# A change to a kernel

A Trainium2 kernel in raw Bass. Each change is traced through the code before it is run; then its result is given, and at the end why.

## The inputs

From the reference program:

~~~python
D_MODEL = 1024
BATCH = 1
SEQ = 256
DEPTH = 2
MLA_HEADS = 6
MLA_Q_RANK = 384
MLA_KV_RANK = 256
MLA_NOPE = 64
MLA_ROPE = 32
MLA_QK = MLA_NOPE + MLA_ROPE
MLA_V = 64
DIFF_HEADS = 4
DIFF_QK = 64
DIFF_V = 2 * DIFF_QK
GQA_HEADS = 6
GQA_KV_HEADS = 2
GQA_GROUP = GQA_HEADS // GQA_KV_HEADS
GQA_DIM = 64
GRID_W = 64
Q_BLOCK = 128
ROPE_THETA = 10000.0
EPS = 1e-6
FFN_HIDDEN = -(-(8 * D_MODEL) // (3 * 256)) * 256
IN_SIZES = [
    MLA_Q_RANK, MLA_KV_RANK, MLA_ROPE,
    DIFF_HEADS * 2 * DIFF_QK, DIFF_HEADS * 2 * DIFF_QK, DIFF_HEADS * DIFF_V,
    GQA_HEADS * GQA_DIM, GQA_KV_HEADS * GQA_DIM, GQA_KV_HEADS * GQA_DIM,
]
IN_WIDTH = sum(IN_SIZES)
IN_OFFSETS = [int(v) for v in np.cumsum(IN_SIZES)[:-1]]
MIX_WIDTH = MLA_HEADS * MLA_V + DIFF_HEADS * DIFF_V + GQA_HEADS * GQA_DIM
HEAD_DIM = 64
NA_HEADS = 8
NA_WIDTH = NA_HEADS * HEAD_DIM
NA_KH_MAX = 8
NA_KW = 16
NA_QCOLS = 16
NA_KCOLS = NA_QCOLS + NA_KW
SW_HEADS = 8
SW_KV_HEADS = 2
SW_WINDOW = 128
def setup_inputs(seed=0):
    out = dict(first_inputs(seed))
    for name, value in second_inputs(seed + 1).items():
        if name != "x":
            out[name + "_2"] = value
    return out
def setup_inputs(seed=0):
    import zlib
    import numpy as np
    out = dict(_drawn_inputs(seed))
    spreads = {}
    factors = {'mla_q_norm': 8.0,
     'mla_kv_norm': 8.0,
     'mla_q_gain': 8.0,
     'mla_k_gain': 8.0,
     'diff_q_gain': 4.109,
     'diff_k_gain': 3.832,
     'diff_out_gain': 4.325,
     'gqa_q_gain': 8.0,
     'gqa_k_gain': 8.0,
     'ffn_norm': 3.022,
     'emb_ln_g_2': 7.748,
     'emb_ln_b_2': 7.743,
     'b_gate_2': 34.288,
     'na_rpb_2': 8.0,
     'sw_sink_2': 64.0}
    for name, (base, spread) in spreads.items():
        noise = np.random.default_rng([zlib.crc32(name.encode()), seed]).standard_normal(out[name].shape)
        drawn = base * np.exp(spread * noise) if base else spread * noise
        out[name] = __import__('jax').numpy.asarray(drawn.astype(out[name].dtype))
    for name, factor in factors.items():
        out[name] = (out[name] * factor).astype(out[name].dtype)
    return out
~~~

## The kernel

This version passes the check below. Parts that the changes do not touch are left out, as marked.

~~~python
import math
from contextlib import ExitStack
import numpy as np
import concourse.bass as bass
from concourse import mybir
F32 = mybir.dt.float32
F32R = mybir.dt.float32r
I32 = mybir.dt.int32
U32 = mybir.dt.uint32
ALU = mybir.AluOpType
ACT = mybir.ActivationFunctionType
AX = mybir.AxisListType
P = 128
S = 256
TB = S // P
D = 1024
KD = D // P
# ... lines 18 to 50 left out
NE = 8
FFE = 3584
# ... lines 53 to 55 left out
RAW = 8
SPLIT = 4
AHEAD = SPLIT - 1
PERIOD = RAW
FC = 256
# ... lines 61 to 70 left out
H_FF1 = FF1 // FC * 6
H_L1 = H_IN1 + H_UQ + H_UKV + H_O + H_FF1
H_MIX2 = sum(halves_of(w) for _, w in chunks_in2()) + 2 * (W_NA // P) + D // P
H_EXP = FFE // FC * 6
# ... lines 75 to 78 left out
H_DENSE = LAYERS * H_L1 + 2 * H_MIX2 + H_FF1
MOE_AT = H_DENSE
TOTAL = MOE_AT + NE * H_EXP
assert 2 * H_EXP % PERIOD == 0 and MOE_AT % 2 == 0 and TOTAL % 2 == 0
# ... lines 83 to 86 left out
def stream_order():
# ... lines 88 to 98 left out
    for x in range(1, NE):
        a = MOE_AT + x * H_EXP
# ... lines 101 to 126 left out
E_HH = E_SIL + TB * FC
E_S = E_HH + TB * FC
# ... lines 129 to 146 left out
class Count:
# ... lines 148 to 151 left out
    def enter(self, i, per):
        self.saved.append((self.base, self.n, per))
        self.base = self.base + (i * per + self.n)
        self.n = 0
    def leave(self, trips):
        base, n, per = self.saved.pop()
        assert self.n == per, (self.n, per)
        self.base, self.n = base, n + trips * per
# ... lines 160 to 162 left out
class Stream:
    def __init__(self):
        self.s, self.periods = 0, 0
    def half(self, d=0):
        s = self.s + d
        return s, self.periods
    def done(self, d=0):
        return self.periods * PERIOD + (self.s + d + 1)
def build(nc, A):
    ctx = ExitStack()
    with ctx:
# ... lines 174 to 180 left out
        X = sb("X", [P, TB, D])
# ... lines 182 to 192 left out
        ident = sb("ident", [P, P])
        colg = sb("colg", [P, LAYERS, CGW])
        bcol = sb("bcol", [P, N_GATE])
        rw = sb("rw", [P, KD, 2 * NE], F32R)
        flag = sb("flag", [P, 8], I32)
        idx = sb("idx", [P, TB, 8], U32)
        bank = [ctx.enter_context(nc.psum_tensor(f"bank{i}", [P, 512], F32)) for i in range(8)]
# ... lines 200 to 211 left out
        HH = arena[:, E_HH:E_S].rearrange("p (t n) -> p t n", t=TB)
        SE = arena[:, E_S:E_S + TB * P].rearrange("p (t n) -> p t n", t=TB)
# ... lines 214 to 226 left out
        hT_hi, hT_lo = x_hi[:, KD:KD + 2, :], x_lo[:, KD:KD + 2, :]
# ... lines 228 to 242 left out
        CW, POS = sm(2 * XW), sm(2 * XW)
        MSK = sm(16)
        oh0, oh1, tmp8 = sm(16), sm(16), sm(16)
        cntm = sm(8)
# ... lines 247 to 252 left out
        tri, ones = tab[:, 2 * D:2 * D + P], tab[:, 2 * D + P:2 * D + 2 * P]
        router = sb("router", [P, KD, NE])
# ... lines 255 to 266 left out
        route_in = sem("route_in")
# ... lines 268 to 318 left out
        route = sem("route")
        pos_full = sem("pos_full")
        plan_done = sem("plan_done")
        se_ready = sem("se_ready")
        xe_full = sem("xe_full")
        xe_hi = sem("xe_hi")
        xe_lo = sem("xe_lo")
# ... lines 326 to 329 left out
        def split_hi(e, st, d):
            s, n = st.half(d)
            slot = s % RAW
            e.wait_ge(raw_in[slot], (n + (s // PERIOD + 1)) * 16)
# ... lines 334 to 340 left out
        def lo_ready(s, n=0):
            if s in POOL_LO:
                return lo_pool, POOL_BEFORE[s] + 1
            return lo_done, n * PERIOD + (s + 1 - POOL_BEFORE[min(s, TOTAL)])
        class Eng:
            def __init__(self, e, kind):
# ... lines 347 to 358 left out
                self.ff = Count()
                self.ln = Count()
                self.chain = Count()
            def link(self, ins):
                ins.then_inc(dve_step, 1)
                self.chain.n += 1
                self.e.wait_ge(dve_step, self.chain.at())
# ... lines 366 to 386 left out
        def tp_stage(E, src, blocks, k0, gain=None, parts=1, banks=(4, 5, 6, 7), between=None):
            e = E.e
            E.pairs = (blocks + 1) // 2
            for b0 in range(0, blocks, 2):
# ... lines 391 to 394 left out
                if E.kind == "pe":
                    wait(e, tp_lo, E.tp.at(1 - len(banks)))
                    for b in range(nb):
                        for tb in range(TB):
                            i = e.transpose(pb[:, b * S + tb * P:b * S + (tb + 1) * P],
                                            src[:, tb, (b0 + b) * P:(b0 + b + 1) * P], ident[:, :])
# ... lines 401 to 434 left out
        def need_rs(E, n=None):
            E.e.wait_ge(rs_ready, E.rs.at() if n is None else n)
        def square_sums(E):
            if E.kind == "act":
                for tb in range(TB):
                    i = nc.scalar.activation(junk[:, tb, :], X[:, tb, :], ACT.Square, accum_out=ssx[:, tb:tb + 1])
                i.then_inc(sq_done, 1)
        def row_scale(E, eps):
            if E.kind == "pool":
                e = E.e
                e.wait_ge(sq_done, E.xr.at(1))
                e.tensor_scalar(msx, ssx, 1.0 / D, eps, ALU.mult, ALU.add).then_inc(msx_done, 1)
# ... lines 447 to 451 left out
        def norm_transposes(E, gain, banks, first=False):
            tp_stage(E, X, KD, 0, gain, parts=2, banks=banks, between=E.prologue if first else None)
            square_sums(E)
            row_scale(E, EPS)
        def gemm_cols(E, width, evac_act, evac_dve, fresh=False, aside=None, kn=KD, b=None):
# ... lines 457 to 465 left out
            for hx in range(nh):
                if fresh:
# ... lines 468 to 488 left out
        def gemm_rows(E, nh, k0, b0=0):
# ... lines 490 to 501 left out
        def scalar_rows(E, fn, b0=0):
# ... lines 503 to 522 left out
        def sums(E, at, n, d, y):
            E.link(E.e.tensor_reduce(ms[:, at:at + TB * n], y.rearrange("p (m d) -> p m d", d=d), AX.X, ALU.add))
        def mean(E, at, n, d, whole):
            a, b = (1.0, EPS * d) if whole else (1.0 / d, EPS)
            return E.e.tensor_scalar(ms[:, at:at + n], ms[:, at:at + n], a, b, ALU.mult, ALU.add)
# ... lines 528 to 540 left out
        def unit(E, bk, dst, srcs, w=P, scale=1.0, gains=None, lag=1):
# ... lines 542 to 546 left out
            if E.kind == "pe":
                wait(e, qk_lo, E.qk.at(1 - lag))
                for b, src in enumerate(srcs):
                    for tb in range(TB):
                        i = e.transpose(pb[:, b * S + tb * P:b * S + (tb + 1) * P], src(tb), ident[:, :])
# ... lines 552 to 572 left out
        def attention(E, maps, aside, act_copies=False, units=None, lag=1):
# ... lines 574 to 591 left out
            for step in range(M + lag + 1):
# ... lines 593 to 596 left out
                if m < M:
# ... lines 598 to 611 left out
                    if E.kind == "dve":
                        e.wait_ge(s_full, g + 1)
                        if "bias" in a:
                            a["bias_wait"](E)
                            wait(e, p_ready, g + 1 - 2)
                            for tb in range(TB):
                                i = e.tensor_tensor_reduce(SS[:, m % 2, tb, :], sbk[:, tb * S:(tb + 1) * S],
                                                           a["bias"][:, tb, :], 1.0, -3.0e38, ALU.add, ALU.max,
# ... lines 620 to 623 left out
                        else:
                            E.link(e.tensor_reduce(mx[:, sc2], sbk[:, :].rearrange("p (t n) -> p t n", t=TB),
                                                   AX.X, ALU.max))
# ... lines 627 to 645 left out
                if 0 <= m < M:
                    g = E.map.at(m)
                    tbk = bank[2]
                    if E.kind == "pe":
# ... lines 650 to 653 left out
                        for kb in range(TB):
                            for tb in range(TB):
                                i = e.transpose(tbk[:, kb * S + tb * P:kb * S + (tb + 1) * P],
                                                PP[:, m % 2, tb, kb * P:(kb + 1) * P], ident[:, :])
# ... lines 658 to 661 left out
                if 0 <= m < M:
# ... lines 663 to 678 left out
                    if E.kind == "dve":
                        if "sink" in a:
                            E.link(e.tensor_tensor(psum_[:, sc2], psum_[:, sc2], esink[:, sc2], ALU.add))
# ... lines 682 to 687 left out
                        if a.get("minus"):
                            tt = t3[:, 0:TB * w].rearrange("p (t n) -> p t n", t=TB)
                            E.link(e.tensor_tensor(tt, src, r, ALU.mult))
                            i = e.tensor_tensor(a["out"], a["out"], tt, ALU.add)
# ... lines 692 to 704 left out
        def add_to_x(E, alpha, banks):
            e = E.e
            if E.kind == "dve":
                for c in range(2):
                    for tb in range(TB):
                        x = X[:, tb, c * 512:(c + 1) * 512]
                        i = e.scalar_tensor_tensor(x, x, alpha, banks[2 * tb + c][:, :], ALU.mult, ALU.add)
# ... lines 712 to 717 left out
        def first_layer(E, l):
# ... lines 719 to 741 left out
            def rotate(part, c, f, at):
# ... lines 743 to 754 left out
                if part == 1 and c == C_DQ:
                    rows_made["diff"] = E.rs.at()
                    if E.kind == "dve":
                        E.link(crossed(E, x, 8, f, [(0, DQ)], z, 0))
                        E.link(e.tensor_tensor(x, x, over_heads(CT[:, :, f:f + DQ], 8), ALU.mult))
                        e.tensor_tensor(x, x, z, ALU.add).then_inc(qk_src, 1)
                    E.qks.n += 1
                if part == 1 and c == C_DK and E.kind == "dve":
                    E.link(turned(E, x, 8, f, [(0, DQ)], heads_view(t1, 8, 64), z, 0))
                    E.link(e.tensor_tensor(t1, t1, t2, ALU.add))
# ... lines 765 to 769 left out
            def latent_squares(part):
# ... lines 771 to 784 left out
                if part == 1:
                    if E.kind == "dve":
                        e.wait_ge(hs_done, E.hs.at())
                        e.tensor_scalar(ms[:, at_l:at_l + 4], ms[:, at_l:at_l + 4], 1.0, EPS, ALU.mult,
                                        ALU.add).then_inc(ms_ready, 1)
                    rsqrt(E, at_l, 4)
                    rows_made["latent"] = E.rs.at()
            def latent_blocks(which):
# ... lines 793 to 796 left out
                places = [(pair_of(b_cq), 0, 2), (pair_of(b_cq + 2, 1), 2, 1),
                          ((x_hi[:, KD:KD + nk, :], x_lo[:, KD:KD + nk, :]), nq, nk)]
                dst, j, n = places[which]
# ... lines 800 to 808 left out
            def gain_column():
                if E.kind == "pe":
                    e.wait_ge(tab_in, (l + 1) * 48)
                    e.wait_ge(qk_lo, E.qk.at())
                    e.transpose(bank[0][:, 0:P], rowv[:, R_OG:R_OG + DV], ident[:, :]).then_inc(og_full, 1)
# ... lines 814 to 816 left out
            def chunk(j, aside, b=None):
# ... lines 818 to 826 left out
                gemm_cols(E, n, scale_act, scale_dve, fresh=c == 0, aside=aside, b=b)
# ... lines 828 to 883 left out
            def tables(part):
# ... lines 885 to 889 left out
                if E.kind == "dve" and part == 2:
                    for j in range(2):
                        a = R_LAM + 2 * j * DQ
                        i = e.tensor_tensor_reduce(t1[:, 0:DQ], rowv[:, a:a + DQ], rowv[:, a + DQ:a + 2 * DQ], 1.0, 0.0,
                                                   ALU.mult, ALU.add, lamv[:, j:j + 1])
# ... lines 895 to 899 left out
                if E.kind == "dve" and part == 3:
                    e.wait_ge(lam_exp, l + 1)
                    E.link(e.tensor_tensor(nlam[:, :], lame[:, 1:2], lame[:, 0:1], ALU.subtract))
                    E.link(e.tensor_scalar(nlam[:, :], nlam[:, :], -lambda_init, None, ALU.add))
# ... lines 904 to 923 left out
            def latent_heads(step):
# ... lines 925 to 936 left out
                if step == 1:
                    if E.kind == "dve":
# ... lines 939 to 941 left out
                        for tb in range(TB):
                            E.link(e.tensor_tensor_reduce(z[:, 0:MROPE], kr[:, tb, 0], kr[:, tb, 0], 1.0, 0.0,
                                                          ALU.mult, ALU.add, ssk[:, tb:tb + 1]))
                        m = ms[:, at_mk:at_mk + nq_].rearrange("p (t h) -> p t h", t=TB)
                        E.link(e.tensor_tensor(m, m, ssk.unsqueeze(2).to_broadcast([P, TB, MH]), ALU.add))
# ... lines 947 to 951 left out
                if step == 2 and E.kind == "dve":
# ... lines 953 to 955 left out
                    E.link(e.tensor_tensor(q4[:, :, :, MNOPE:MQK], q4[:, :, :, MNOPE:MQK], zq, ALU.add))
                if step == 3 and E.kind == "dve":
# ... lines 958 to 962 left out
                    E.link(e.tensor_tensor(kr1, kr1, kr2, ALU.add))
# ... lines 964 to 975 left out
            def grouped(part, c, h, f, at):
# ... lines 977 to 989 left out
                if part == 1 and c == C_GQ:
                    rows_made["gqa"] = E.rs.at()
                    if E.kind == "dve":
                        E.link(crossed(E, x, h, f, turns, z, 0))
                        E.link(e.tensor_tensor(x, x, over_heads(CT[:, :, f:f + GD], h), ALU.mult))
                        e.tensor_tensor(x, x, z, ALU.add).then_inc(qk_src, 1)
                        drain_dve(E)
                    E.qks.n += 1
                if part == 1 and c == C_GK and E.kind == "dve":
                    E.link(turned(E, x, h, f, turns, heads_view(y, h, GD), z, 0))
                    E.link(e.tensor_tensor(heads_view(y, h, GD), heads_view(y, h, GD), z, ALU.add))
# ... lines 1001 to 1166 left out
                maps.append(dict(q=(b_gq + h % gg, kv * 64, kv * 64 + 64), k=(b_gq + gg, kv * 64, kv * 64 + 64),
                                 rows=rows(at_g + 2 * (h % gg) + kv, GH), rows_made=lambda: rows_made["gqa"],
                                 width=GD, ready=lambda: ready[MH],
                                 v=lambda kb, kv=kv: H[:, kb, C_GV + kv * GD:C_GV + (kv + 1) * GD],
                                 out=O[:, :, MH * MV + DH * DV + h * GD:MH * MV + DH * DV + (h + 1) * GD]))
            attention(E, maps, fill, act_copies=True, units=units, lag=2)
            out_unit(2, 9, 1, 0)
            out_half(9)
            if E.kind == "dve":
                e.wait_ge(w_used, E.st.done(-1))
            add_to_x(E, 1.0, bank[4:8])
            norm_transposes(E, colg[:, l, CG_FFN:CG_FFN + KD], (0, 1))
            if l + 1 < LAYERS:
                pool_tables(E, l + 1)
            else:
                pool_ln(E, 0)
            tail = ffn(E, FF1 // FC, TB, scaled=True)
            if l + 1 == LAYERS:
                return tail
            tail(False)
# ... lines 1187 to 1193 stand in the diff
                if enter is not None:
                    enter(True)
                E.st.s += nc_ * 6 - (4 if enter is not None else 0) - (4 if tbs == TB else 0)
                E.ff.n += nc_ if tbs == TB else 0
# ... lines 1198 to 1205 stand in the diff
                        w = slice(j * 512, (j + 1) * 512)
                        for tb in range(tbs):
                            t = slice(t0 + tb * P, t0 + (tb + 1) * P)
                            i = mm3(e, bank[b0 + tb][:, :], x_hi[:, k, t], x_lo[:, k, t], wh[:, w], wl[:, w],
                                    k == 0, k == KD - 1)
                    return i
                if E.kind == "pe" and hx == 0 and not free:
                    wait(e, h_ready, E.ff.at())
# ... lines 1214 to 1220 stand in the diff
                    tr = [bank[2][:, f * T:(f + 1) * T] for f in range(2)]
                else:
                    tr = [bank[2 + f][:, 0:T] for f in range(2)]
                more = hook if hook is not None and step is not None else lambda step: None
# ... lines 1225 to 1232 stand in the diff
                    e.wait_ge(ht_full, n)
                    if tbs == 1:
                        i = nc.scalar.copy(hT_hi[:, :, 0:T], both)
                    else:
                        for f in range(2):
                            i = nc.scalar.copy(hT_hi[:, f, 0:T], tr[f])
                    (more(step) or i).then_inc(ht_hi, 1)
                if E.kind == "dve":
                    e.wait_ge(ht_hi, n)
                    if tbs == 1:
                        i = e.tensor_tensor(hT_lo[:, :, 0:T], both, hT_hi[:, :, 0:T].bitcast(F32), ALU.subtract)
                    else:
# ... lines 1245 to 1251 stand in the diff
                    for tb in range(tbs):
                        i = nc.scalar.activation(SIL[:, tb, :], bank[b0 + tb][:, 0:FC], ACT.Silu,
                                                 scale=rsx[:, tb:tb + 1] if scaled else 1.0)
                    i.then_inc(sil_done, 1)
                if E.kind == "dve":
                    e.wait_ge(sil_done, n)
                    for tb in range(tbs):
                        up = bank[b0 + tb][:, FC:2 * FC]
                        if scaled:
                            i = e.scalar_tensor_tensor(HH[:, tb, :], up, rsx[:, tb:tb + 1], SIL[:, tb, :],
                                                       ALU.mult, ALU.mult)
                        else:
                            i = e.tensor_tensor(HH[:, tb, :], SIL[:, tb, :], up, ALU.mult)
                    i.then_inc(h_ready, 1)
            def down(hx, first, last):
                def use(wh, wl):
                    for tb in range(tbs):
                        t = slice(tb * P, (tb + 1) * P)
                        for c in range(2):
                            w = slice(c * 512, (c + 1) * 512)
                            i = mm3(e, bank[4 + 2 * tb + c][:, :], hT_hi[:, hx, t], hT_lo[:, hx, t],
                                    wh[:, w], wl[:, w], first and hx == 0, last and hx == 1)
                    return i
                if E.kind == "pe" and hx == 0:
                    e.wait_ge(ht_lo, E.ff.at())
                E.half_step(use)
            def chunk(first=False, step=None, free=False):
                gu_half(0, free=free)
                gu_half(1)
                turn(step)
                gu_half(2)
                gu_half(3)
                act_mul()
                down(0, first, False)
                down(1, first, False)
                E.ff.n += 1
            if chain:
                for x in range(chain):
                    buf = x % 2
                    def pieces(step, x=x, buf=buf):
                        if 2 <= step < 2 + KD // 2 + 2:
                            if E.kind == "pe" and step == 2:
# ... lines 1294 to 1315 stand in the diff
                down(1, False, True)
                output(E, chain, 1 - chain % 2)
                return
            if enter is not None:
                def part(tb, hx, wh, wl):
                    t = slice(tb * P, (tb + 1) * P)
                    for j in range(2):
                        k = 2 * hx + j
                        w = slice(j * 512, (j + 1) * 512)
                        i = mm3(e, bank[early + tb][:, :], x_hi[:, k, t], x_lo[:, k, t], wh[:, w], wl[:, w],
                                k == 0, k == KD - 1)
                    return i
                enter(part)
            else:
                for hx in range(4):
                    gu_half(hx, fresh=hook is None, b0=early)
            if scaled and E.kind in ("act", "dve"):
                need_scale(E)
            act_mul(early)
            E.ff.n += 1
            if hook is not None:
                hook(0)
            last = nc_ if tbs == 1 else nc_ - 1
            for c in range(1, last):
                chunk(first=c == 1, step=c, free=c == 1 and tbs == TB)
            if tbs == 1:
                turn()
                down(0, False, True)
                down(1, False, True)
                return
            for hx in range(4):
                gu_half(hx)
                if hx == 1:
                    turn()
            act_mul()
            E.ff.n += 1
            return ffn_tail(E, turn, hT_hi, hT_lo)
        def ffn_tail(E, turn, a_hi, a_lo):
# ... lines 1354 to 1367 left out
            def tail(skew):
                if E.kind == "pe":
                    e.wait_ge(ht_lo, E.ff.at(-1))
# ... lines 1371 to 1373 left out
                    turn(hT=(b_hi, b_lo))
# ... lines 1375 to 1378 left out
                    e.wait_ge(ht_lo, E.ff.at())
# ... lines 1380 to 1390 left out
                if E.kind != "pool":
                    turn(hT=(b_hi, b_lo))
# ... lines 1393 to 1398 left out
        def ln_add(E, tb, alpha, banks, landed=None):
            e = E.e
            if E.kind == "dve":
                for c in range(2):
                    x = X[:, tb, c * 512:(c + 1) * 512]
                    if landed is not None:
                        e.wait_ge(landed, 1 + 2 * c + tb)
                    i = e.scalar_tensor_tensor(x, x, alpha, banks[2 * tb + c][:, :], ALU.mult, ALU.add,
                                               accum_out=sx[:, 2 * tb + c:2 * tb + c + 1])
                E.link(i)
                E.link(e.tensor_tensor(negmu[:, tb:tb + 1], sx[:, 2 * tb:2 * tb + 1], sx[:, 2 * tb + 1:2 * tb + 2],
                                       ALU.add))
                e.tensor_scalar(negmu[:, tb:tb + 1], negmu[:, tb:tb + 1], -1.0 / D, None, ALU.mult).then_inc(
                    mu_ready, 1)
        def ln_scale(E, tb):
# ... lines 1414 to 1416 left out
            if E.kind == "act":
                e.wait_ge(mu_ready, n)
                nc.scalar.activation(junk[:, tb, :], X[:, tb, :], ACT.Square, bias=negmu[:, one],
# ... lines 1420 to 1426 left out
        def ln_mid(E, tb):
            e = E.e
            if E.kind == "dve":
                e.wait_ge(lnb_in, E.ln.at(1) * 16)
                e.wait_ge(mu_ready, TB * E.ln.at() + tb + 1)
                E.link(e.scalar_tensor_tensor(XS[:, tb, :], X[:, tb, :], negmu[:, tb:tb + 1], GB[:, 0:D],
                                              ALU.add, ALU.mult))
        def ln_last(E, tb):
            e = E.e
            if E.kind == "dve":
                e.wait_ge(ln_rs, TB * E.ln.at() + tb + 1)
                for c in range(2):
                    w = slice(c * 512, (c + 1) * 512)
                    e.scalar_tensor_tensor(X[:, tb, w], XS[:, tb, w], rsx[:, tb:tb + 1],
                                           GB[:, D + c * 512:D + (c + 1) * 512], ALU.mult, ALU.add).then_inc(
                                               tp_src, 1)
        def tb_blocks(E, tb, banks):
            e = E.e
            t = slice(tb * P, (tb + 1) * P)
            for u in range(2):
# ... lines 1447 to 1449 left out
                if E.kind == "pe":
                    e.wait_ge(tp_src, E.src.at(2 * tb + u + 1))
                    for b in range(4):
                        k = 4 * u + b
                        i = e.transpose(pb[:, b * P:(b + 1) * P], X[:, tb, k * P:(k + 1) * P], ident[:, :])
# ... lines 1455 to 1462 left out
        def crossing(E, alpha, tail, part, routed=False):
# ... lines 1464 to 1527 left out
        def second_mixer(E, l, enter):
# ... lines 1529 to 1619 left out
            def bias_columns():
                if E.kind == "pe":
                    e.wait_ge(gb_in, (l + 1) * 16)
                    e.transpose(bank[4][:, 0:N_GATE], GT[0:N_GATE, N_GATE - 3, 0:P],
                                ident[0:N_GATE, 0:N_GATE]).then_inc(bc_full, 1)
# ... lines 1625 to 1627 left out
            def rotary():
                if E.kind == "dve":
# ... lines 1630 to 1633 left out
                    for tb in range(TB):
# ... lines 1635 to 1645 left out
                        E.link(e.tensor_tensor(x, y, z, ALU.add))
# ... lines 1647 to 1688 left out
            def gated(j):
# ... lines 1690 to 1692 left out
                if E.kind == "dve":
# ... lines 1694 to 1699 left out
                    e.tensor_tensor(z, z, g, ALU.add).then_inc(yg_src, 1)
# ... lines 1701 to 1722 left out
            enter(values_part)
# ... lines 1724 to 1833 left out
        def split_router(E):
            e = E.e
            if E.kind == "act":
                nc.scalar.copy(rw[:, :, 0:NE], router[:, :, :]).then_inc(rw_split, 1)
            if E.kind == "dve":
                e.wait_ge(rw_split, 1)
                e.tensor_tensor(rw[:, :, NE:2 * NE], router[:, :, :], rw[:, :, 0:NE].bitcast(F32),
# ... lines 1841 to 1843 left out
        def logits(E, tb):
            t = slice(tb * P, (tb + 1) * P)
            o = bank[0][:, tb * 2 * NE:(tb + 1) * 2 * NE]
# ... lines 1847 to 1850 left out
        def moe(E, enter):
            e = E.e
            enter(None, True)
# ... lines 1854 to 1858 left out
            if E.kind == "dve":
                e.wait_ge(lg_full, 1)
                E.link(e.tensor_reduce(lg.rearrange("p (t n) -> p t n", t=TB), bank[0][:, 0:4 * NE].rearrange(
                    "p (t a n) -> p t n a", t=TB, a=2), AX.X, ALU.add))
# ... lines 1863 to 1867 left out
                E.link(i)
                E.link(e.tensor_copy(ixf.rearrange("p (t n) -> p t n", t=TB), idx[:, :, :]))
                m3 = m8.rearrange("p (t n) -> p t n", t=TB)
                x3 = ixf.rearrange("p (t n) -> p t n", t=TB)
                io = iota8.unsqueeze(1).to_broadcast([P, TB, 8])
                v3 = lambda a: a.rearrange("p (t n) -> p t n", t=TB)
                e.tensor_tensor(v3(oh0), io, x3[:, :, 0:1].to_broadcast([P, TB, 8]), ALU.is_equal)
                e.tensor_tensor(v3(oh1), io, x3[:, :, 1:2].to_broadcast([P, TB, 8]), ALU.is_equal)
                e.tensor_tensor(dv.unsqueeze(2), m3[:, :, 1:2], m3[:, :, 0:1], ALU.subtract).then_inc(top_done, 1)
                e.wait_ge(exp_done, 1)
                E.link(e.tensor_scalar(w1, ev, 1.0, None, ALU.add))
                E.link(e.reciprocal(w0, w1))
                E.link(e.tensor_tensor(w1, w0, ev, ALU.mult))
                e.memset(CW, 0.0)
                E.link(e.memset(POS, -1.0))
                cw3, ps3 = [a.rearrange("p (t n) -> p t n", t=TB)[:, :, 0:NE] for a in (CW, POS)]
                e.tensor_tensor(cw3, v3(oh0), w0.unsqueeze(2).to_broadcast([P, TB, 8]), ALU.mult)
                E.link(e.tensor_tensor(v3(tmp8), v3(oh1), w1.unsqueeze(2).to_broadcast([P, TB, 8]), ALU.mult))
                E.link(e.tensor_tensor(cw3, cw3, v3(tmp8), ALU.add))
                e.tensor_tensor(MSK, oh0, oh1, ALU.add).then_inc(route, 1)
# ... lines 1888 to 1910 stand in the diff
                with e.If(over > 0):
                    experts(E, 1)
                    if E.kind == "pe":
                        e.wait_ge(ye_ready, 2 * NE)
            if E.kind == "pe":
                e.wait_ge(ye_left, NE)
                scatter(E, 1, last=True)
        def select(E, e_col, part, buf):
            e = E.e
            if E.kind == "dve":
                for tb in range(TB):
                    pos = POS[:, tb * XW:(tb + 1) * XW][:, e_col]
                    e.tensor_scalar(SE[:, tb, :], iota[:, part * P:(part + 1) * P], pos, None, ALU.is_equal)
                for tb in range(TB):
                    cw = CW[:, tb * XW:(tb + 1) * XW][:, e_col]
                    i = e.tensor_copy(cw_in[:, 2 * buf + tb:2 * buf + tb + 1], cw)
                i.then_inc(se_ready, 1)
        def gather_piece(E, p, buf, out=bank[2][:, 2 * P:4 * P]):
            e = E.e
            o3 = out.rearrange("p (k n) -> p k n", n=P)
            t = slice(buf * P, (buf + 1) * P)
            if E.kind == "pe":
                if p > KD // 2:
                    for tb in range(TB):
                        i = e.matmul(out[:, 0:1], SE[:, tb, :], cw_in[:, 2 * buf + tb:2 * buf + tb + 1],
                                     start=tb == 0, stop=tb == TB - 1)
                    return i
                for j in range(2):
                    o = out[:, j * P:(j + 1) * P]
                    if p < KD // 2:
                        k = 2 * p + j
                        for tb in range(TB):
                            i = e.matmul(o, X[:, tb, k * P:(k + 1) * P], SE[:, tb, :], start=tb == 0,
                                         stop=tb == TB - 1)
                    else:
                        i = e.transpose(o, SE[:, j, :], ident[:, :])
                return i
            if E.kind == "act":
                if p < KD // 2:
                    return nc.scalar.copy(x_hi[:, 2 * p:2 * p + 2, t], o3)
                if p == KD // 2:
                    return nc.scalar.copy(SET[:, buf, :], out)
                return nc.scalar.copy(cw_slot[:, buf:buf + 1], out[:, 0:1])
            if E.kind == "dve" and p < KD // 2:
                return e.tensor_tensor(x_lo[:, 2 * p:2 * p + 2, t], o3, x_hi[:, 2 * p:2 * p + 2, t].bitcast(F32),
                                       ALU.subtract)
        def scatter(E, buf, first=False, last=False):
            e = E.e
            def onto(c, tb):
                for part in (YE_hi, YE_lo):
                    i = e.matmul(sum_bank[2 * tb + c][:, :], SET[:, buf, tb * P:(tb + 1) * P],
                                 part[:, c * 512:(c + 1) * 512], start=first and part is YE_hi,
                                 stop=last and part is YE_lo, skip_group_check=True)
                return i
            if not last:
                for tb in range(TB):
                    for c in range(2):
                        onto(c, tb)
                return
            onto(0, 0).then_inc(sc_full, 1)
            onto(0, 1).then_inc(sc_full, 1)
# ... lines 1972 to 1983 stand in the diff
                    if p == 0:
                        e.wait_ge(se_ready, part * (NE + 1) + 1)
                        if part:
                            e.wait_ge(ye_ready, NE)
                    elif p >= KD // 2:
                        e.wait_ge(xe_lo, n - 2)
                    gather_piece(E, p, 0, out).then_inc(xe_full, 1)
                if E.kind == "act":
                    e.wait_ge(xe_full, n)
                    gather_piece(E, p, 0, out).then_inc(xe_hi, 1)
                if E.kind == "dve":
# ... lines 1995 to 2015 stand in the diff
            def hook(step):
                if step == 0:
                    select(E, nxt, part, 1 - buf)
                    if E.kind == "pe":
                        e.wait_ge(ye_ready, n - 1)
                        scatter(E, 1 - buf)
                        e.wait_ge(se_ready, n + (part + 1))
                elif 2 <= step < 2 + pieces:
                    return gather_piece(E, step - 2, 1 - buf)
            ffn(E, FFE // FC, 1, buf * P, hook)
            output(E, n, buf)
        def output(E, n, buf):
            e = E.e
            if E.kind == "act":
                e.wait_ge(w_used, E.st.done(-1))
                for c in range(2):
                    nc.scalar.mul(YE_hi[:, c * 512:(c + 1) * 512], bank[4 + c][:, :], cw_slot[:, buf:buf + 1]).then_inc(
                        ye_hi if c else ye_left_hi, 1)
            if E.kind == "dve":
                for c in range(2):
                    w = slice(c * 512, (c + 1) * 512)
                    e.wait_ge(ye_hi if c else ye_left_hi, n)
                    e.scalar_tensor_tensor(YE_lo[:, w], bank[4 + c][:, :], cw_slot[:, buf:buf + 1],
                                           YE_hi[:, w].bitcast(F32), ALU.mult, ALU.subtract).then_inc(
                                               ye_ready if c else ye_left, 1)
        def program(E):
# ... lines 2042 to 2063 left out
            for l in range(LAYERS):
                tail = second_mixer(E, l, entering(tail, alpha))
                alpha = ALPHA
                if l == 0:
                    tail = ffn(E, FF1 // FC, TB, enter=entering(tail, alpha))
# ... lines 2069 to 2078 left out
        def pool_ln(E, n):
            if E.kind == "pool":
# ... lines 2081 to 2083 left out
                if n == 0:
                    e.dma_start(tri, A["tri"]).then_inc(route_in, 16)
                    e.dma_start(ones, A["ones"]).then_inc(route_in, 16)
                e.dma_start(GB, A["lngb"][n:n + 1, :].to_broadcast([P, 2 * D])).then_inc(lnb_in, 16)
        def pool_mixer(E, l):
# ... lines 2089 to 2091 left out
            if l:
                e.wait_ge(o_done, LAYERS * N_MAP1 + l * N_MAP2)
                e.wait_ge(h_ready, (LAYERS + l) * (FF1 // FC))
# ... lines 2095 to 2111 left out
        def _(sp):
            sp.dma_start(X[:, :, :], A["x"].rearrange("(t p) n -> p t n", p=P)).then_inc(x_in, 16)
            sp.dma_start(ident[:, :], A["ident"]).then_inc(first_in, 16)
# ... lines 2115 to 2133 left out
            for h in range(LEAD):
                sp.wait_ge(*lo_ready(TOTAL + h - RAW))
                load((TOTAL + h) % RAW, (MOE_AT + h) // 2, h % 2)
            sp.wait_ge(plan_done, 1)
            over = sp.value_load(flag[0:1, 0:1], min_val=0, max_val=1)
            with sp.If(over > 0):
                n = TOTAL - MOE_AT
                rounds2 = (n - LEAD) // RAW
                with sp.Fori(0, rounds2) as i:
                    for h in range(LEAD, LEAD + RAW):
                        sp.wait_ge(*lo_ready(TOTAL + h - RAW, i))
                        load((TOTAL + h) % RAW, bass.ds(i * (RAW // 2) + (MOE_AT + h) // 2, 1), h % 2)
                for h in range(LEAD + rounds2 * RAW, n + LEAD):
                    sp.wait_ge(*lo_ready(TOTAL + h - RAW))
                    load((TOTAL + h) % RAW, (MOE_AT + h % n) // 2, h % 2)
            for tb in range(TB):
                for c in range(2):
                    w = slice(c * 512, (c + 1) * 512)
                    sp.wait_ge(tp_src, SOURCES - 3 + 2 * tb + c)
                    sp.dma_start(A["out"].rearrange("(t p) n -> p t n", p=P)[:, tb, w], X[:, tb, w]).then_inc(out_done, 16)
# ... lines 2154 to 2179 left out
def _ffn(wg, wu, wd):
    n = wg.shape[1] // FC
    def gu(c):
        s = slice(c * FC, (c + 1) * FC)
        return _halves_cols(np.concatenate([wg[:, s], wu[:, s]], 1), 512)
    def dn(c):
        return _halves_rows(wd[c * FC:(c + 1) * FC])
    out = [gu(0)]
    for c in range(1, n):
        out += [gu(c), dn(c - 1)]
# ... lines 2190 to 2205 left out
def _layout(a):
# ... lines 2207 to 2218 left out
    for l in range(LAYERS):
# ... lines 2220 to 2224 left out
        else:
            for x in range(NE):
# ... lines 2227 to 2243 left out
    one, zero = np.ones((S, MNOPE), np.float32), np.zeros((S, MNOPE), np.float32)
# ... lines 2245 to 2254 left out
    out["router"] = np.ascontiguousarray(f("moe_router_2")[0].reshape(KD, P, NE).transpose(1, 0, 2)).reshape(P, KD * NE)
# ... lines 2256 to 2266 left out
    out["ident"] = np.eye(P, dtype=np.float32)
    out["iota"] = np.broadcast_to(t.astype(np.float32), (P, S))
    out["iota8"] = np.broadcast_to(np.arange(NE, dtype=np.float32), (P, NE))
    out["tri"] = np.triu(np.ones((P, P), np.float32), 1)
    out["ones"] = np.ones((P, P), np.float32)
# ... lines 2272 to 2283 left out
~~~

## The check

Each version is built for the chip and then run in the instruction-level simulator with its race detector on. The run must end, and the outputs must be finite and agree with the reference within bounds. A version can fail by a data race, a semaphore race, a deadlock, NaN or inf, wrong values, a read of memory that it has not written, or a refusal by the build. The simulator fills memory that was never written with NaN and refuses most reads of bytes that still belong to an earlier tile. The race detector takes semaphore waits and drains, with what follows from them, as order. Queue order serves between TensorE's matmuls and transposes, except in the row-tile case below; on another engine it does not order a compute instruction's write after an earlier compute instruction's read, whatever the distance. It also counts as data races, when nothing orders them, two engines on one PSUM bank and 32-partition quadrant, reads included; two matmuls from different row tiles of one tiling mode into one bank and quadrant; and two Pool instructions in which different Q7 cores both read or both write the same 16 partitions, the cores being counted from each operand's start partition. A wait on an engine's compute instruction covers its earlier compute instructions. Most reads of SBUF or PSUM bytes last written under another tensor's name are refused, padding included.

## Change 1, to the kernel above

~~~diff
--- before.py
+++ after.py
@@ -1187,7 +1187,7 @@
             if E.kind == "dve":
                 e.wait_ge(w_used, E.st.done(-1))
             add_to_x(E, 1.0, bank[4:8])
-        def ffn(E, nc_, tbs, t0=0, hook=None, scaled=False, chain=0, enter=None):
+        def ffn(E, nc_, tbs, t0=0, hook=None, scaled=False, chain=0, enter=None, opening=None):
             e = E.e
             T = tbs * P
             if E.kind == "pool":
@@ -1198,8 +1198,8 @@
                 if tbs == TB:
                     return ffn_tail(E, None, None, None)
                 return
-            early = 2 if tbs == TB else (4 if chain else 0)
-            def gu_half(hx, fresh=False, t0=t0, b0=0, free=False):
+            early = 2 if tbs == TB else 0
+            def gu_half(hx, fresh=False, t0=t0, b0=0, free=False, tbs=tbs):
                 def use(wh, wl):
                     for j in range(2):
                         k = 2 * hx + j
@@ -1214,7 +1214,7 @@
                 if fresh:
                     need(E, 2 * hx)
                 E.half_step(use)
-            def turn(step=None, hook=hook, hT=(hT_hi, hT_lo)):
+            def turn(step=None, hook=hook, hT=(hT_hi, hT_lo), gathered=False):
                 n = E.ff.at()
                 hT_hi, hT_lo = hT
                 if tbs == 1:
@@ -1225,8 +1225,12 @@
                 if E.kind == "pe":
                     e.wait_ge(h_ready, n)
                     for f in range(2):
-                        for tb in range(tbs):
-                            i = e.transpose(tr[f][:, tb * P:(tb + 1) * P], HH[:, tb, f * P:(f + 1) * P], ident[:, :])
+                        for tb in range(TB if gathered else tbs):
+                            if gathered:
+                                i = e.matmul(tr[f], HH[:, tb, f * P:(f + 1) * P], SE[:, tb, :], start=tb == 0,
+                                             stop=tb == TB - 1)
+                            else:
+                                i = e.transpose(tr[f][:, tb * P:(tb + 1) * P], HH[:, tb, f * P:(f + 1) * P], ident[:, :])
                     (more(step) or i).then_inc(ht_full, 1)
                 both = bank[2][:, 0:2 * T].rearrange("p (f n) -> p f n", f=2)
                 if E.kind == "act":
@@ -1245,7 +1249,7 @@
                         for f in range(2):
                             i = e.tensor_tensor(hT_lo[:, f, 0:T], tr[f], hT_hi[:, f, 0:T].bitcast(F32), ALU.subtract)
                     (more(step) or i).then_inc(ht_lo, 1)
-            def act_mul(b0=0):
+            def act_mul(b0=0, tbs=tbs):
                 n = E.ff.at(1)
                 if E.kind == "act":
                     e.wait_ge(w_used, E.st.done(-1))
@@ -1294,22 +1298,29 @@
                                 e.wait_ge(se_ready, x + 2)
                             return gather_piece(E, step - 2, 1 - buf)
                     for c in range(nc_):
-                        b0 = 0 if x or c else early
+                        if not x and not c:
+                            opening(lambda hx: gu_half(hx, t0=0, b0=6, free=True, tbs=TB),
+                                    lambda: act_mul(6, TB))
+                            E.ff.n += 1
+                            continue
                         for hx in range(4):
-                            gu_half(hx, t0=buf * P, b0=b0, free=x == 0 and c < 2)
-                            if hx == 1 and (x or c):
-                                turn(c, pieces)
-                        act_mul(b0)
+                            if not x and c == 1 and E.kind == "pe":
+                                e.wait_ge(xe_lo, hx + 1)
+                            gu_half(hx, t0=buf * P, free=x == 0 and c < 2)
+                            if hx == 1:
+                                if not x and c == 1 and E.kind == "pe":
+                                    e.wait_ge(xe_lo, KD // 2 + 2)
+                                turn(c, pieces, gathered=not x and c == 1)
+                        act_mul()
                         if x and c == 1 and E.kind == "pe":
                             e.wait_ge(ye_ready, x)
                             scatter(E, 1 - buf, first=x == 1)
-                        if x or c:
-                            down(0, c == 1, c == 0)
-                            down(1, c == 1, c == 0)
+                        down(0, c == 1, c == 0)
+                        down(1, c == 1, c == 0)
+                        if c == (0 if x else 1):
+                            select(E, slice(x + 1, x + 2), 0, 1 - buf)
                         if c == 0:
-                            select(E, slice(x + 1, x + 2), 0, 1 - buf)
-                            if x:
-                                output(E, x, 1 - buf)
+                            output(E, x, 1 - buf)
                         E.ff.n += 1
                 turn()
                 down(0, False, True)
@@ -1888,23 +1899,43 @@
             if E.kind == "act":
                 e.wait_ge(top_done, 1)
                 nc.scalar.activation(ev, dv, ACT.Exp).then_inc(exp_done, 1)
-            if E.kind == "pe":
-                e.wait_ge(route_in, 32)
-                e.wait_ge(route, 1)
-                e.matmul(bank[2][:, 0:8], tri[:, :], MSK[:, 0:8], start=True, stop=True)
-                e.matmul(bank[2][:, 8:16], ones[:, :], MSK[:, 0:8], start=True, stop=False)
-                e.matmul(bank[2][:, 8:16], tri[:, :], MSK[:, 8:16], start=False, stop=True)
-                e.matmul(bank[2][:, 16:24], ones[:, :], MSK[:, 0:8], start=True, stop=False)
-                e.matmul(bank[2][:, 16:24], ones[:, :], MSK[:, 8:16], start=False, stop=True).then_inc(pos_full, 1)
-            if E.kind == "dve":
-                e.wait_ge(pos_full, 1)
-                E.link(e.tensor_scalar(ps3, bank[2][:, 0:16].rearrange("p (t n) -> p t n", t=TB), 1.0, None, ALU.add))
-                E.link(e.tensor_tensor(ps3, ps3, v3(MSK), ALU.mult))
-                E.link(e.tensor_scalar(ps3, ps3, -1.0, None, ALU.add))
-                E.link(e.tensor_reduce(cntm[:, 0:1], bank[2][:, 16:24], AX.X, ALU.max))
-                E.link(e.tensor_scalar(cntm[:, 1:2], cntm[:, 0:1], float(P) + 0.5, None, ALU.is_gt))
-                e.tensor_copy(flag[:, 0:1], cntm[:, 1:2]).then_inc(plan_done, 1)
-            experts(E, 0)
+            def places():
+                if E.kind == "pe":
+                    e.wait_ge(route_in, 32)
+                    e.wait_ge(route, 1)
+                    e.matmul(bank[2][:, 0:8], tri[:, :], MSK[:, 0:8], start=True, stop=True)
+                    e.matmul(bank[2][:, 8:16], ones[:, :], MSK[:, 0:8], start=True, stop=False)
+                    e.matmul(bank[2][:, 8:16], tri[:, :], MSK[:, 8:16], start=False, stop=True)
+                    e.matmul(bank[2][:, 16:24], ones[:, :], MSK[:, 0:8], start=True, stop=False)
+                    e.matmul(bank[2][:, 16:24], ones[:, :], MSK[:, 8:16], start=False, stop=True).then_inc(pos_full, 1)
+                if E.kind == "dve":
+                    e.wait_ge(pos_full, 1)
+                    E.link(e.tensor_scalar(ps3, bank[2][:, 0:16].rearrange("p (t n) -> p t n", t=TB), 1.0, None, ALU.add))
+                    E.link(e.tensor_tensor(ps3, ps3, v3(MSK), ALU.mult))
+                    E.link(e.tensor_scalar(ps3, ps3, -1.0, None, ALU.add))
+                    E.link(e.tensor_reduce(cntm[:, 0:1], bank[2][:, 16:24], AX.X, ALU.max))
+                    E.link(e.tensor_scalar(cntm[:, 1:2], cntm[:, 0:1], float(P) + 0.5, None, ALU.is_gt))
+                    e.tensor_copy(flag[:, 0:1], cntm[:, 1:2]).then_inc(plan_done, 1)
+            def opening(gu, act):
+                if E.kind == "pe":
+                    gu(0)
+                    gu(1)
+                    places()
+                    gu(2)
+                    arrive(E, 0, range(0, 3))
+                    gu(3)
+                    arrive(E, 0, range(3, KD // 2 + 2))
+                else:
+                    gu(0)
+                    places()
+                    select(E, slice(0, 1), 0, 0)
+                    gu(1)
+                    gu(2)
+                    arrive(E, 0, range(0, 3))
+                    gu(3)
+                    act()
+                    arrive(E, 0, range(3, KD // 2 + 2))
+            ffn(E, FFE // FC, 1, chain=NE, opening=opening)
             if E.kind in ("pe", "act", "dve"):
                 e.wait_ge(plan_done, 1)
                 over = e.value_load(flag[0:1, 0:1], min_val=0, max_val=1)
@@ -1972,12 +2003,11 @@
             e.wait_ge(ye_ready, NE)
             onto(1, 0).then_inc(sc_full, 1)
             onto(1, 1).then_inc(sc_full, 1)
-        def experts(E, part):
+        def arrive(E, part, ps):
             e = E.e
             pieces = KD // 2 + 2
-            select(E, slice(0, 1), part, 0)
             banks = (0, 4, 5, 2, 5, 2)
-            for p in range(pieces):
+            for p in ps:
                 n = part * pieces + p + 1
                 out = bank[banks[p]][:, 2 * P:4 * P]
                 if E.kind == "pe":
@@ -1995,21 +2025,23 @@
                     e.wait_ge(xe_hi, n)
                     i = gather_piece(E, p, 0, out)
                     (i if i is not None else e.engine_nop()).then_inc(xe_lo, 1)
+        def experts(E, part):
+            e = E.e
+            pieces = KD // 2 + 2
+            select(E, slice(0, 1), part, 0)
+            arrive(E, part, range(pieces))
             if E.kind == "pe":
                 e.wait_ge(xe_lo, part * pieces + KD // 2)
             s0 = E.st.s
-            if part == 0:
-                ffn(E, FFE // FC, 1, chain=NE)
-            else:
-                with e.Fori(0, NE // 2) as x:
-                    E.st.s = MOE_AT
-                    E.st.periods = x * (2 * H_EXP // PERIOD) + NE * H_EXP // PERIOD
-                    E.ff.enter(x, 2 * (FFE // FC))
-                    for buf in range(2):
-                        expert(E, 1, buf, x * 2 + (NE + buf + 1), bass.ds(x * 2 + (buf + 1), 1))
-                    E.ff.leave(NE // 2)
-                E.st.s = s0
-                E.st.periods = 0
+            with e.Fori(0, NE // 2) as x:
+                E.st.s = MOE_AT
+                E.st.periods = x * (2 * H_EXP // PERIOD) + NE * H_EXP // PERIOD
+                E.ff.enter(x, 2 * (FFE // FC))
+                for buf in range(2):
+                    expert(E, 1, buf, x * 2 + (NE + buf + 1), bass.ds(x * 2 + (buf + 1), 1))
+                E.ff.leave(NE // 2)
+            E.st.s = s0
+            E.st.periods = 0
         def expert(E, part, buf, n, nxt):
             e = E.e
             pieces = KD // 2 + 2
~~~

### Trace

1. The hunks, in order.
- `ffn` signature: new argument `opening`.
- `early`: the chain value 4 goes; `gu_half` takes `tbs`.
- `turn`: new `gathered` form, matmuls of `HH` with `SE` into `tr[f]` in `bank[2]`.
- `act_mul` takes `tbs`; with `TB` it touches `SIL[:, 0:2]`, `HH[:, 0:2]`.
- Chain loop: trip x=0, c=0 becomes `opening` on banks 6, 7 over all 256 tokens; trip c=1 gains PE waits on `xe_lo`; the `select` of x=0 moves to c=1.
- `moe`: the position code becomes `places`; `opening` interleaves `gu`, `places`, `select`, `arrive`, `act`.
- `experts` splits: `arrive(E, part, ps)` holds the piece loop, banks `(0, 4, 5, 2, 5, 2)`.
- `experts` keeps only the `Fori` form, called with part 1.

2. Counts. `opening` runs `gu(0)` to `gu(3)` on every engine and one `E.ff.n += 1` follows, as on the old first trip. With `nc_` = 3584/256 = 14, `down` runs for c=1..13 at x=0 and all c later, as before. `select` count: one in `opening`, one per x, 9 in all, matching `part * (NE + 1) + 1` = 10 for part 1. `xe_*` end at 6. Pool returns from `moe` before the chain; the printed `select`, `arrive` and `places` hold no pool branch. The counts agree.

3. Do `x_hi`/`x_lo` collide between the new full-token gate-up and the gather? `gu(hx)` reads blocks k=2hx, 2hx+1, columns 0:256. ACT piece p writes `x_hi[:, 2 * p:2 * p + 2, t]`, columns 0:128, after `xe_full >= p+1`. PE order: gu0, gu1, places, gu2, pieces 0..2, gu3, pieces 3..5. Piece 0 follows gu0, piece 2 follows gu2, piece 3 follows gu3. A wait on the piece's matmul covers the earlier PE instructions, so each overwrite follows its read. The first write of `x_hi`/`x_lo` for both token blocks lies in `enter(None, True)` and `crossing`, left out; `logits(E, tb)` suggests both blocks exist, and PE reaches `route` only after gu1. Not decidable here.

4. Banks 6 and 7. Readers are ACT and DVE in `act()`, after `w_used >= E.st.done(-1)`, the gu3 half. Next writers: `sum_bank` is left out, but `scatter(first=x == 1)` comes at x=1, long after PE has waited on `h_ready`. Earlier readers of banks 6, 7 sit in `crossing`, left out.

5. Deadlock in `opening`? PE needs `route` after gu1; DVE gives it before `opening`. DVE `places` needs `pos_full`, which needs halves 0 and 1 split low before DVE does its `gu(1)`. `AHEAD` = 3 points to splits running ahead; `half_step` is left out. PE piece 0 needs `se_ready >= 1`, given by DVE's `select` right after `places`. Piece 4 (n=5) waits `xe_lo >= 3`, given before DVE's `gu(3)`. Piece 5 waits `xe_lo >= 4`, given after `act()`, which needs only gu3, already issued. No cycle appears in the printed lines.

6. Banks of the arriving pieces. Piece 0 writes `bank[0]` after `se_ready`, which follows DVE's read of the logits. Piece 3 writes `bank[2]`; DVE's `places` reads come before `select`, so `se_ready >= 1` covers them. Piece 4 reuses `bank[5]` after `xe_lo >= 3`, piece 5 reuses `bank[2]` after `xe_lo >= 4`. ACT then DVE read each bank in order through `xe_hi`. These close.

7. Trip x=0, c=1 on PE. `xe_lo >= hx + 1` covers piece hx's `x_lo` and, through `xe_hi`, `x_hi`; hx=0 also frees `bank[0]`. Before the turn, `xe_lo >= 6` frees `bank[2]` from ACT's read of piece 5. `turn` waits `h_ready >= n`, the increment of `act_mul(6, TB)`. `down(0)` writes banks 4, 5 after `ht_lo`; their piece readers are covered by `xe_lo >= 6`.

8. Values of the gathered turn. `matmul(tr[f], HH[:, tb, f*P:(f+1)*P], SE[:, tb, :])` contracts over tokens and gives hidden by slot, the same layout as the transpose. The f=0 group stops before the f=1 group starts in the same bank; the Trainium skill, PSUM — Partial Sum Buffer, says a first matmul clears the written bits and leaves the data, so f=0's columns survive. Both operands are fp32 views, like `X` and `SE` in `gather_piece`. Empty slots give zero columns, as a zero gathered row did.

9. Is `SE` overwritten too early? The second `select` now follows `down` at c=1 on DVE, after DVE's `ht_hi` wait in `turn`, which follows `ht_full` on the gathered matmul. `more(1)` returns nothing since pieces start at step 2. PE at c=2 waits `se_ready >= x + 2`. Ordered.

10. `act_mul` at c=1 writes `SIL[:, 0]` and `HH[:, 0]`. DVE's earlier read of `SIL` is covered: ACT waits `ht_full`, after PE's `h_ready` wait. `HH` is rewritten after `sil_done`, after `w_used` of a half issued behind the gathered matmuls. The sizes hold `TB * FC`. The definition of `SIL`, and whether `junk` or `XS` share these arena bytes, is left out.

11. Semaphore `xe_hi`: does its order change? ACT increments it after `xe_full`; DVE waits for n per piece. One engine increments each of `xe_full`, `xe_hi`, `xe_lo`, in queue order, so a wait on value n names one instruction. For pieces 4 and 5 DVE increments by `engine_nop()`, which is an engine instruction behind its `xe_hi` wait. The new PE wait for 6 rests on that; part 1's waits continue from 7.

12. `output` at c==0: x=0 has left by `continue`, so `output(E, x, ...)` runs for x=1..7 plus the final one, 8 in all. `select(slice(x + 1, x + 2))` at x=7 reads column 8 of `XW`, unchanged.

13. Part 1. `experts(E, 1)` has `select`, `arrive(range(6))`, the wait `xe_lo >= 6 + 4`, then the loop: the same instructions as before. `hT_hi` is block KD onward of `x_hi`, apart from blocks 0..7.

14. Neighbours on DVE: `select` reads `POS` after the linked writes in `places`, and `cw_in` is written before `se_ready`. `tensor_copy(flag...)` follows a link. `gu(0)` is inserted between the `MSK` write and `places`; it is a weight split on other buffers.

15. Weighing. No printed line shows an unordered pair or a cycle. The riskiest printed access is the gathered matmul into `bank[2]` reading `HH` and `SE`; it is closed by `e.wait_ge(xe_lo, KD // 2 + 2)` and `e.wait_ge(h_ready, n)`, and `SE` is held by the moved `select`. The remaining risk lies in unseen code: gu0 and gu1 read `x_hi`/`x_lo` and write banks 6, 7 with no printed wait, a possible data race. The forecast is a pass.

Verdict before the run: it passes the check (chance of passing: 66 in 100).

### Result

The version passed the check. It also gave the right result on a Trainium2 chip.

## Why change 1 passed

A near version failed with a data race:

~~~text
PsumBankConflict: PSUM bank conflict (core 0): Activation READ(bank2) and the earlier PE WRITE(bank2) both use PSUM bank 2, partitions 0-31, and nothing orders them: the earlier instruction is PE instruction #7024 and engine Activation is only synchronized with PE instructions through #7009.
Prior Instruction I-10713 :  PE Matmult out=[dt.float32@bank2_set+128:[[512, 128], [1, 128]]] in=[dt.float32@arena_set+1024:[[11328, 128], [1, 128]], dt.float32@arena_set+640:[[11328, 128], [1, 128]]] start_tensor_calc=True stop_tensor_calc=False tile_size=(128, 128) tile_position=(0, 0) 
[cut]
~~~

From that version to this one:

~~~diff
--- before.py
+++ after.py
@@ -1309,4 +1309,6 @@
                             gu_half(hx, t0=buf * P, free=x == 0 and c < 2)
                             if hx == 1:
+                                if not x and c == 1 and E.kind == "pe":
+                                    e.wait_ge(xe_lo, KD // 2 + 2)
                                 turn(c, pieces, gathered=not x and c == 1)
                         act_mul()
~~~

The tightest place is the gathered `turn` at x=0, c=1. It writes `bank[2]` just after `arrive` has used that bank for pieces 3 and 5 (`banks = (0, 4, 5, 2, 5, 2)`). The per-half waits `xe_lo >= hx + 1` have reached only 2 by then, and PE's wait `e.wait_ge(xe_lo, n - 2)` before piece 5 in `arrive` has reached 4. These cover pieces 0 to 3 and leave ACT's copies of pieces 4 and 5 open. The line `e.wait_ge(xe_lo, KD // 2 + 2)` waits for 6. That value comes from DVE's `engine_nop()` of piece 5, behind `xe_hi >= 6`, which is ACT's copy into `cw_slot`. All readers of `bank[2]` are then done, and the `SET` copy from `bank[5]` too.

The near version lacks this line. Its message shows a PE matmul at `bank2_set+128`, width 128, `start_tensor_calc=True`, both inputs in `arena`: this is `tr[1]`, the f=1 gathered matmul of `HH` with `SE`. The Activation read is not named; the printed lines leave only piece 5's copy of column 256 into `cw_slot`. Piece 3's copy is covered by `xe_lo >= 4`, piece 4 reads `bank[5]`, and the copy in `turn` waits on `ht_full`.

The deciding rule comes from the message and from the Trainium skill, PSUM — Partial Sum Buffer: two engines on one bank and quadrant collide even at different columns, with an error and wrong reads. Before the change, the chain began only after all pieces were issued and `xe_lo` had reached 4, and the first `turn` waited on an `h_ready` that DVE gave behind piece 5. Now `act()` gives that `h_ready` before pieces 3 to 5, so it no longer covers them.

The trace in hindsight. The forecast was right. Step 7 decided it: "`xe_lo >= 6` frees `bank[2]` from ACT's read of piece 5", the very line the near version lacks; step 15 named it as the riskiest access. Steps 3, 4, 5 and 10 rested on left-out lines: the writers of `x_hi`/`x_lo` in `crossing`, `sum_bank` and the earlier readers of banks 6 and 7, `half_step` with a guess from `AHEAD` = 3, and the place of `SIL` in `arena`. The pass settles these for the check: no race on `gu(0)` and `gu(1)`, no cycle in `opening`, right values from the gathered matmul.

To carry over. When a stage that stages data through PSUM banks is moved to overlap the next stage, list each bank it uses and find, before the next TensorE write to that bank, a wait whose value covers the last reader. Disjoint columns of one bank and quadrant give no protection.
